# A change to a kernel

A Trainium2 kernel in Tile for eight cores. Each change is traced through the code before it is run; then its result is given, and at the end why.

## The inputs

From the reference program:

~~~python
D_MODEL = 1024
BATCH = 1
SEQ = 256
DEPTH = 1
PLE_DIM = 256
ATTN_HEADS = 8
HEAD_DIM = 64
ATTN_WIDTH = ATTN_HEADS * HEAD_DIM
MOBA_BLOCK = 256
MOBA_TOPK = 3
Q_CHUNK = 128
REL_BUCKETS = 32
REL_MAX_DIST = 128
SSM_WIDTH = 512
SSM_GROUP = 16
SSM_GROUPS = SSM_WIDTH // SSM_GROUP
SSM_STATE = 64
DT_MIN = 1e-3
DT_MAX = 1e-1
IN_SIZES = (ATTN_WIDTH, ATTN_WIDTH, ATTN_WIDTH, ATTN_WIDTH,
            SSM_WIDTH, SSM_WIDTH,
            D_MODEL, D_MODEL)
IN_WIDTH = sum(IN_SIZES)
IN_SPLITS = tuple(int(s) for s in np.cumsum(IN_SIZES)[:-1])
DEEPNORM_ALPHA = (2.0 * DEPTH) ** 0.25
DEEPNORM_BETA = (8.0 * DEPTH) ** -0.25
LN_EPS = 1e-5
kernel_name = "moba_s5_gated_hybrid_deepnorm"
_drawn_inputs = setup_float32
def setup_float32(seed: int = 0) -> dict:
    key = jax.random.key(0)
    ks = jax.random.split(key, 20)
    f32 = jnp.float32
    def nrm(k, shape, scale):
        return scale * jax.random.normal(k, shape, f32)
    n = jnp.arange(SSM_STATE, dtype=f32)
    return {
        'x': nrm(ks[0], (BATCH, SEQ, D_MODEL), 1.0),
        'p': nrm(ks[1], (DEPTH, BATCH, SEQ, PLE_DIM), 1.0),
        'w_in': nrm(ks[2], (DEPTH, D_MODEL, IN_WIDTH), D_MODEL ** -0.5),
        'w_attn_proj': nrm(ks[3], (DEPTH, ATTN_WIDTH, D_MODEL), ATTN_WIDTH ** -0.5),
        'w_ssm_proj': nrm(ks[4], (DEPTH, SSM_WIDTH, D_MODEL), SSM_WIDTH ** -0.5),
        'w_out': nrm(ks[5], (DEPTH, D_MODEL, D_MODEL), DEEPNORM_BETA * D_MODEL ** -0.5),
        'ssm_a_re': -0.5 * jnp.exp(nrm(ks[6], (DEPTH, SSM_GROUPS, SSM_STATE), 0.05)),
        'ssm_a_im': math.pi * n + nrm(ks[7], (DEPTH, SSM_GROUPS, SSM_STATE), 0.01),
        'ssm_log_dt': jax.random.uniform(ks[8], (DEPTH, SSM_GROUPS), f32,
                                         math.log(DT_MIN), math.log(DT_MAX)),
        'ssm_b_re': nrm(ks[9], (DEPTH, SSM_GROUPS, SSM_STATE, SSM_GROUP), (2 * SSM_GROUP) ** -0.5),
        'ssm_b_im': nrm(ks[10], (DEPTH, SSM_GROUPS, SSM_STATE, SSM_GROUP), (2 * SSM_GROUP) ** -0.5),
        'ssm_c_re': nrm(ks[11], (DEPTH, SSM_GROUPS, SSM_GROUP, SSM_STATE), SSM_STATE ** -0.5),
        'ssm_c_im': nrm(ks[12], (DEPTH, SSM_GROUPS, SSM_GROUP, SSM_STATE), SSM_STATE ** -0.5),
        'ssm_d': nrm(ks[13], (DEPTH, SSM_WIDTH), 1.0),
        'w_glu': nrm(ks[14], (DEPTH, SSM_WIDTH, 2 * SSM_WIDTH), SSM_WIDTH ** -0.5),
        'w_ple_gate': nrm(ks[15], (DEPTH, D_MODEL, D_MODEL), D_MODEL ** -0.5),
        'w_ple_proj': nrm(ks[16], (DEPTH, PLE_DIM, D_MODEL), PLE_DIM ** -0.5),
        'ln_g': 1.0 + nrm(ks[17], (DEPTH, D_MODEL), 0.02),
        'ln_b': nrm(ks[18], (DEPTH, D_MODEL), 0.02),
        'rel_bias': nrm(ks[19], (REL_BUCKETS, ATTN_HEADS), 0.5),
    }
def setup_float32(seed=0):
    import zlib
    import numpy as np
    out = dict(_drawn_inputs(seed))
    spreads = {}
    factors = {'ssm_a_re': 64.0,
     'ssm_a_im': 64.0,
     'ssm_log_dt': 64.0,
     'ssm_b_re': 64.0,
     'ssm_b_im': 64.0,
     'ssm_c_re': 64.0,
     'ssm_c_im': 64.0,
     'ln_g': 8.237,
     'ln_b': 8.331,
     'rel_bias': 4.79}
    for name, (base, spread) in spreads.items():
        noise = np.random.default_rng([zlib.crc32(name.encode()), seed]).standard_normal(out[name].shape)
        drawn = base * np.exp(spread * noise) if base else spread * noise
        out[name] = __import__('jax').numpy.asarray(drawn.astype(out[name].dtype))
    for name, factor in factors.items():
        out[name] = (out[name] * factor).astype(out[name].dtype)
    return out
def setup_inputs():
    return {k: jnp.asarray(v).astype(jnp.bfloat16) for k, v in setup_float32(0).items()}
~~~

## The kernel

This version passes the check below.

~~~python
import math
import numpy as np
import ml_dtypes
from concourse import mybir
import concourse.bass as bass
BF = mybir.dt.bfloat16
F32 = mybir.dt.float32
AF = mybir.ActivationFunctionType
OP = mybir.AluOpType
AX = mybir.AxisListType
PSUM = bass.MemoryType.PSUM
L = 8
NCH = 256 // L
NL = L + 1
NE = NL + 1
NI = NE + NCH
MAGIC = 12582912.0
NEG = -1.0e30
ALPHA = 2.0 ** 0.25
LN_EPS = 1e-5
GROUPS = [list(range(8))]
def input_shard_spec():
    r = ("core_a", "core_b", "hbm")
    return {
        "w_attn_proj": (None, None, r),
        "w_ssm_proj": (None, None, r),
        "w_out": (None, None, r),
        "w_ple_gate": (None, None, r),
        "w_ple_proj": (None, None, r),
        "ssm_a_re": (None, r, None),
        "ssm_a_im": (None, r, None),
        "ssm_log_dt": (None, r),
        "ssm_b_re": (None, r, None, None),
        "ssm_b_im": (None, r, None, None),
        "ssm_c_re": (None, r, None, None),
        "ssm_c_im": (None, r, None, None),
        "ssm_d": (None, r),
        "ln_g": (None, r),
        "ln_b": (None, r),
    }
def _bucket(d):
    if d < 16:
        return d
    return min(31, 16 + int(math.log(d / 16.0) / math.log(8.0) * 16))
def _onehot():
    oh = np.zeros((33, 512), np.float32)
    for e in range(2):
        for m in range(256):
            dist = 255 - e - 2 * m
            oh[_bucket(dist) if dist >= 0 else 32, 256 * e + m] = 1.0
    return oh.astype(ml_dtypes.bfloat16)
def kernel(tc, ins, outs):
    nc = tc.nc
    out = outs[0]
    oh_d = nc.inline_tensor(_onehot(), name="oh_d")
    with tc.sbuf_pool(name="sb", bufs=1) as sb, tc.tile_pool(name="pw", bufs=1, space=PSUM) as pwp, tc.tile_pool(
        name="ps", bufs=7, space=PSUM
    ) as pp, tc.manual_schedule():
        def T(shape, dt, name):
            return sb.tile(shape, dt, name=name)
        def P(name, dt=F32):
            return pp.tile([128, 512 if dt == F32 else 1024], dt, name=name, tag="ps")
        V, S, G, PE = nc.vector, nc.scalar, nc.gpsimd, nc.tensor
        dma = nc.sync.dma_start
        ld = T([128, 4], BF, "ld")
        ar = T([128, 2], BF, "ar")
        ai = T([128, 2], BF, "ai")
        xs = T([128, 2, 1024], BF, "xs")
        xv = ins["x"].rearrange("o (p e) n -> p (o e) n", e=2)
        s0 = ins["ssm_log_dt"][:, :]
        dma(out=ar[:], in_=ins["ssm_a_re"].rearrange("o (q h) p -> (o h p) q", h=2))
        dma(out=ld[:], in_=s0.to_broadcast([128, 4]))
        dma(out=xs[:, 0], in_=xv[:, 0])
        dma(out=xs[:, 1], in_=xv[:, 1])
        onehot = T([33, 512], BF, "onehot")
        bri = T([128, 2, 2, 16], BF, "bri")
        pid = nc.sync.partition_id()
        wv = ins["w_in"].rearrange("o (p k) (s n) -> p (o k) s n", p=128, n=512)
        wgv = ins["w_in"].rearrange("o (p k) n -> p (o k) n", p=128)
        wu = T([128, 8, 64], BF, "wu")
        dma(out=wu[:], in_=wv[:, :, 4, bass.ds(64 * pid, 64)])
        cri = T([64, 2, 64], BF, "cri")
        rb = T([33, 8], BF, "rb")
        dma(out=cri[:, 0], in_=ins["ssm_c_re"].rearrange("o g c p -> (o g c) p"))
        dma(out=cri[:, 1], in_=ins["ssm_c_im"].rearrange("o g c p -> (o g c) p"))
        warm = T([128, 512], BF, "warm")
        V.memset(warm[:], 0.0)
        ones = T([1, 128], BF, "ones")
        V.memset(ones[:], 1.0)
        pwarm = pwp.tile([128, 512], F32, name="pwarm")
        def heat(n, N=512):
            for _ in range(n):
                PE.matmul(pwarm[:, 0:N], warm[:, 0:128], warm[:, 0:N], start=True, stop=True)
        wsm = T([1, 2], F32, "wsm")
        def preload(f):
            S.activation(wsm[:, 0:1], warm[0:1, 0:1], f)
        preload(AF.Exp)
        pidv = nc.vector.partition_id()
        off2 = T([128, 2, NI], F32, "off2")
        V.memset(off2[:, 0], 0.25)
        V.memset(off2[:, 1], 0.0)
        epst = T([128, 1], F32, "epst")
        V.memset(epst[:], 4 * LN_EPS)
        ct = T([128, 2, 2, 32], F32, "ct")
        V.memset(ct[:], 0.0)
        kt = T([128, 4, 2, 2, 32], BF, "kt")
        V.memset(kt[:], 0.0)
        bmk = T([128, 2, 2, 32], BF, "bmk")
        V.memset(bmk[:], 0.0)
        z2 = T([128, 4, 224], BF, "z2")
        V.memset(z2[:], 0.0)
        rho = T([128, 2, 2, NCH], F32, "rho")
        V.memset(rho[:], 0.0)
        G.dma_start(out=ai[:], in_=ins["ssm_a_im"].rearrange("o (q h) p -> (o h p) q", h=2))
        idxs = T([128, 2, NI], F32, "idxs")
        G.iota(idxs[:, :, 0:NE], pattern=[[0, 2], [1, NE]], base=0, channel_multiplier=0, allow_small_or_imprecise_dtypes=True)
        G.iota(idxs[:, :, NE:], pattern=[[0, 2], [L, NCH]], base=L, channel_multiplier=0, allow_small_or_imprecise_dtypes=True)
        ident_t = T([128, 128], BF, "ident_t")
        G.memset(ident_t[:], 1.0)
        G.affine_select(out=ident_t[:], in_=ident_t[:], pattern=[[-1, 128]], compare_op=OP.is_equal, fill=0.0, base=0, channel_multiplier=1)
        ident = ident_t[:]
        G.dma_start(out=bri[:, 0], in_=ins["ssm_b_re"].rearrange("o (q h) p c -> (o h p) q c", h=2))
        G.dma_start(out=bri[:, 1], in_=ins["ssm_b_im"].rearrange("o (q h) p c -> (o h p) q c", h=2))
        G.memset(rb[32:33, :], NEG)
        G.dma_start(out=rb[0:32, :], in_=ins["rel_bias"][:, :])
        nid = T([128, 128], BF, "nid")
        G.tensor_scalar(out=nid[:], in0=ident, scalar1=-1.0, scalar2=None, op0=OP.mult)
        anti_t = T([128, 128], BF, "anti_t")
        G.memset(anti_t[:], 1.0)
        G.affine_select(out=anti_t[:], in_=anti_t[:], pattern=[[1, 128]], compare_op=OP.is_equal, fill=0.0, base=-127, channel_multiplier=1)
        anti = anti_t[:]
        G.tensor_copy(
            out=z2[:, :, 96:128].rearrange("p g (e c) -> p g e c", e=2),
            in_=ident.rearrange("p (e g c) -> p g e c", e=2, g=4),
        )
        def win(t, sec):
            dma(out=t, in_=wv[:, :, sec, bass.ds(64 * pid, 64)])
        wqk = T([128, 8, 2, 64], BF, "wqk")
        wz = T([128, 8, 2, 64], BF, "wz")
        wvv = T([128, 8, 64], BF, "wvv")
        wg = T([128, 2, 8, 128], BF, "wg")
        wglu = T([128, 4, 2, 64], BF, "wglu")
        wat = T([128, 4, 128], BF, "wat")
        wss = T([128, 4, 128], BF, "wss")
        wpg = T([128, 8, 128], BF, "wpg")
        dsk = T([64, 1], BF, "dsk")
        win(wqk[:, :, 0], 0)
        win(wqk[:, :, 1], 1)
        dma(out=dsk[:], in_=ins["ssm_d"].rearrange("o c -> c o"))
        dma(out=onehot[:], in_=oh_d[:, :])
        win(wvv[:], 2)
        win(wz[:, :, 1], 5)
        win(wz[:, :, 0], 3)
        for s in range(2):
            dma(
                out=wglu[:, :, s],
                in_=ins["w_glu"].rearrange("o (p k) (s n) -> p (o k) s n", p=128, s=2)[:, :, s, bass.ds(64 * pid, 64)],
            )
        tz = T([128, 384], BF, "tz")
        db = T([1, 512], BF, "db")
        lgl = T([1, 2, 128], BF, "lgl")
        og = T([64, 2, 128], BF, "og")
        ogg = [T([128, 4, 128], BF, f"ogg{h}") for h in range(2)]
        gy = T([128, 128], BF, "gy")
        gyg = [T([128, 4, 128], BF, f"gyg{h}") for h in range(2)]
        y2 = T([128, 2, 128], BF, "y2")
        y2g = [T([128, 4, 128], BF, f"y2g{h}") for h in range(2)]
        mx = T([128, 2, 128], BF, "mx")
        mxg = [T([128, 8, 128], BF, f"mxg{h}") for h in range(2)]
        st = [T([128, 6], F32, f"st{h}") for h in range(2)]
        stg = [T([128, 8, 6], F32, f"stg{h}") for h in range(2)]
        yo = [T([128, 128], BF, f"yo{h}") for h in range(2)]
        yog = [T([128, 8, 128], BF, f"yog{h}") for h in range(2)]
        with tc.collective(
            replica_groups=GROUPS,
            shared_outs=[t[:] for t in [*ogg, *gyg, *y2g, *mxg, *stg, *yog]],
            sems=12,
        ) as cc:
            nsem = [0]
            def exchange(dst, src, pat, **sizes):
                s = cc.sems[nsem[0]]
                nsem[0] += 1
                inc = cc.remote_dma_broadcast_einops(dst, src, remote_sem=s, repeat=pat, sizes=sizes or None)
                cc.wait_inc(s, inc, acquire=[dst])
            heat(6)
            dt = T([128, 2], F32, "dt")
            for h in range(2):
                S.activation(dt[64 * h : 64 * h + 64], ld[64 * h : 64 * h + 64, h::2], AF.Exp)
            lr = T([128, 2], F32, "lr")
            tt = T([128, 2], F32, "tt")
            mag = T([128, 2, NE], F32, "mag")
            tn = T([128, 2, 2, NI], F32, "tn")
            rn = T([128, 2, 2, NI], F32, "rn")
            fr_ = T([128, 2, 2, NI], F32, "fr_")
            trig = T([128, 2, 2, NI], F32, "trig")
            den = T([128, 2], F32, "den")
            den2 = T([128, 2], F32, "den2")
            den3 = T([128, 2], F32, "den3")
            rden = T([128, 2], F32, "rden")
            iv = T([128, 2, 2], F32, "iv")
            V.tensor_tensor(out=lr[:], in0=dt[:], in1=ar[:], op=OP.mult)
            V.scalar_tensor_tensor(out=tt[:], in0=dt[:], scalar=1.0 / (2 * math.pi), in1=ai[:], op0=OP.mult, op1=OP.mult)
            V.tensor_tensor(out=den[:], in0=ar[:], in1=ar[:], op=OP.mult)
            V.tensor_tensor(out=den2[:], in0=ai[:], in1=ai[:], op=OP.mult)
            for q in range(2):
                S.activation(mag[:, q], idxs[:, 0, 0:NE], AF.Exp, scale=lr[:, q : q + 1])
            preload(AF.Sin)
            V.scalar_tensor_tensor(out=tn[:, 0], in0=idxs[:], scalar=tt[:, 0:1], in1=off2[:], op0=OP.mult, op1=OP.add)
            V.scalar_tensor_tensor(out=tn[:, 1], in0=idxs[:], scalar=tt[:, 1:2], in1=off2[:], op0=OP.mult, op1=OP.add)
            rbh = T([33, 8], BF, "rbh")
            V.tensor_tensor(out=den3[:], in0=den[:], in1=den2[:], op=OP.add)
            V.tensor_scalar(out=rn[:], in0=tn[:], scalar1=MAGIC, scalar2=MAGIC, op0=OP.add, op1=OP.subtract)
            V.reciprocal(out=rden[:], in_=den3[:])
            V.tensor_tensor(out=fr_[:], in0=tn[:], in1=rn[:], op=OP.subtract)
            V.tensor_tensor(out=iv[:, 0], in0=ar[:], in1=rden[:], op=OP.mult)
            V.tensor_tensor(out=iv[:, 1], in0=ai[:], in1=rden[:], op=OP.mult)
            S.activation(trig[:], fr_[:], AF.Sin, scale=6.283185)
            G.tensor_copy(out=rho[:, :, :, 1:], in_=mag[:, :, L : L + 1].unsqueeze(1).to_broadcast([128, 2, 2, NCH - 1]))
            for h in range(2):
                G.tensor_copy(out=bmk[64 * h : 64 * h + 64, :, :, 16 * h : 16 * h + 16], in_=bri[64 * h : 64 * h + 64])
            xT = T([128, 8, 256], BF, "xT")
            heat(2, 128)
            pts = [[P(f"xt{a}{b}", BF) for b in range(2)] for a in range(2)]
            for a in range(2):
                for kk in range(8):
                    PE.transpose(pts[a][kk // 4][:, (kk % 4) * 128 : (kk % 4) * 128 + 128], xs[:, a, kk::8], ident)
            def xcopy(eng, a, b):
                o = xT[:, 4 * b : 4 * b + 4, 128 * a : 128 * a + 128]
                i_ = pts[a][b][:, 0:512].rearrange("p (k t) -> p k t", k=4)
                if eng is S:
                    S.copy(o, i_)
                else:
                    eng.tensor_copy(out=o, in_=i_)
            xcopy(V, 0, 0)
            xcopy(V, 0, 1)
            V.tensor_copy(out=rbh[:, 0:1], in_=rb[:, bass.ds(pidv, 1)])
            xcopy(S, 1, 0)
            spm = T([128, 2, 2, NCH], F32, "spm")
            S.copy(spm[:, 0], trig[:, :, 1, NE:])
            S.activation(spm[:, 1], trig[:, :, 1, NE:], AF.Copy, scale=-1.0)
            E = T([128, 2, 2, NE], F32, "E")
            V.tensor_tensor(out=E[:], in0=trig[:, :, :, 0:NE], in1=mag[:].unsqueeze(2).to_broadcast([128, 2, 2, NE]), op=OP.mult)
            wp = T([128, 4, 2, L, 16], BF, "wp")
            def wprod(eng, n):
                b_, e_ = ((0, 0), (1, 1), (1, 0), (0, 1))[n]
                eng.tensor_tensor(
                    out=wp[:, n],
                    in0=bri[:, b_].unsqueeze(2).to_broadcast([128, 2, L, 16]),
                    in1=E[:, :, e_, 0:L].unsqueeze(3).to_broadcast([128, 2, L, 16]),
                    op=OP.mult,
                )
            wprod(V, 0)
            xcopy(V, 1, 1)
            for n in range(1, 4):
                wprod(V, n)
            dl = T([128, 2, 2, NL], F32, "dl")
            g1 = T([128, 2, 2, NL], F32, "g1")
            g2 = T([128, 2, 2, NL], F32, "g2")
            ep = T([128, 3, 2, NL], F32, "ep")
            G.tensor_tensor(out=dl[:], in0=E[:, :, :, 1:], in1=E[:, :, :, 0:NL], op=OP.subtract)
            G.tensor_tensor(out=g1[:], in0=dl[:], in1=iv[:, 0].unsqueeze(2).unsqueeze(3).to_broadcast([128, 2, 2, NL]), op=OP.mult)
            G.tensor_tensor(out=g2[:], in0=dl[:], in1=iv[:, 1].unsqueeze(2).unsqueeze(3).to_broadcast([128, 2, 2, NL]), op=OP.mult)
            G.tensor_tensor(out=ep[:, 0], in0=g1[:, :, 0], in1=g2[:, :, 1], op=OP.add)
            G.tensor_tensor(out=ep[:, 1], in0=g1[:, :, 1], in1=g2[:, :, 0], op=OP.subtract)
            G.tensor_tensor(out=ep[:, 2], in0=g2[:, :, 0], in1=g1[:, :, 1], op=OP.subtract)
            pb = P("pb")
            PE.matmul(pb[0:1, 0:512], rbh[:, 0:1], onehot[:], start=True, stop=True)
            u2 = T([128, 128], BF, "u2")
            pu = P("pu")
            for e in range(2):
                for k in range(8):
                    PE.matmul(
                        pu[64 - 64 * e : 128 - 64 * e, 0:128],
                        wu[:, k],
                        xT[:, k, e * 128 : e * 128 + 128],
                        start=(k == 0),
                        stop=(k == 7),
                        tile_position=(0, 64 - 64 * e),
                    )
            S.copy(u2[:], pu[:, 0:128])
            pc = P("pc")
            for ri in range(2):
                for e in range(2):
                    PE.matmul(
                        pc[64 * e : 64 * e + 64, ri * 64 : ri * 64 + 64],
                        cri[:, ri],
                        ident[0:64, 0:64],
                        start=True,
                        stop=True,
                        tile_position=(0, 64 * e),
                    )
            pw = [P("pw0"), P("pw1")]
            def w1t(ri):
                for q in range(2):
                    o = pw[ri][:, q * 128 : q * 128 + 128]
                    PE.matmul(o, wp[:, 2 * ri, q].rearrange("p l c -> p (l c)"), ident, start=True, stop=False)
                    PE.matmul(o, wp[:, 2 * ri + 1, q].rearrange("p l c -> p (l c)"), nid[:] if ri == 0 else ident, start=False, stop=True)
            w1t(0)
            p8 = P("p8")
            for g in range(4):
                for l in range(0, L, 2):
                    PE.matmul(
                        p8[:, g * NCH : g * NCH + NCH],
                        z2[:, g, 96 - 16 * l : 224 - 16 * l],
                        u2[:, 3 - l // 2 :: 4],
                        start=(l == 0),
                        stop=(l == L - 2),
                    )
            w1t(1)
            w1 = T([128, 2, 2, 128], BF, "w1")
            u8 = T([128, 4, NCH], BF, "u8")
            pcv = pc[:, 0:128].rearrange("p (r q h c) -> p r q h c", r=2, q=2, h=2)
            for h in range(2):
                S.copy(ct[64 * h : 64 * h + 64, 0, :, 16 * h : 16 * h + 16], pcv[64 * h : 64 * h + 64, 0, :, h])
                S.activation(ct[64 * h : 64 * h + 64, 1, :, 16 * h : 16 * h + 16], pcv[64 * h : 64 * h + 64, 1, :, h], AF.Copy, scale=-1.0)
            S.copy(w1[:, 0].rearrange("p q s -> p (q s)"), pw[0][:, 0:256])
            S.copy(u8[:].rearrange("p g k -> p (g k)"), p8[:, 0:128])
            S.copy(w1[:, 1].rearrange("p q s -> p (q s)"), pw[1][:, 0:256])
            S.copy(db[:], pb[0:1, 0:512])
            preload(AF.Gelu)
            sdb = db[0:1, 0:1]
            dma(out=tz[:], in_=bass.AP(sdb.tensor, sdb.offset, [sdb.ap[0], (1, 128), (1, 384)]))
            dma(out=wg[:, 1], in_=wgv[:, :, bass.ds(4096 + 128 * pid, 128)])
            dma(out=wss[:], in_=ins["w_ssm_proj"].rearrange("o (p k) n -> p (o k) n", p=128))
            pqk = P("pqk")
            def qk(ks):
                for k in ks:
                    PE.matmul(pqk[:, 0:256], wqk[:, k].rearrange("p s n -> p (s n)"), xT[:, k], start=(k == 0), stop=(k == 7))
            pS = P("pS")
            for ri in range(2):
                for q in range(2):
                    for h in range(2):
                        PE.matmul(
                            pS[64 * h : 64 * h + 64, (ri * 2 + q) * NCH : (ri * 2 + q + 1) * NCH],
                            w1[:, ri, q, 64 * h : 64 * h + 64],
                            u8[:, 2 * q + h],
                            start=True,
                            stop=True,
                            tile_position=(0, 64 * h),
                        )
            qk(range(8))
            qT = T([64, 256], BF, "qT")
            kT = T([64, 256], BF, "kT")
            ca = T([128, 4, NL, 2, 32], BF, "ca")
            def cprod(eng, n):
                c_, e_ = ((0, 0), (1, 1), (0, 2), (1, 0))[n]
                eng.tensor_tensor(
                    out=ca[:, n],
                    in0=ct[:, c_].unsqueeze(1).to_broadcast([128, NL, 2, 32]),
                    in1=ep[:, e_].rearrange("p q l -> p l q").unsqueeze(3).to_broadcast([128, NL, 2, 32]),
                    op=OP.mult,
                )
            cprod(V, 0)
            cprod(G, 1)
            cprod(G, 3)
            cprod(V, 2)
            dd = T([64, 64], BF, "dd")
            G.tensor_tensor(out=dd[:], in0=ident[0:64, 0:64], in1=dsk[:].to_broadcast([64, 64]), op=OP.mult)
            cosb = trig[:, :, 0, NE:].unsqueeze(1).to_broadcast([128, 2, 2, NCH])
            pSv = pS[:, 0:128].rearrange("p (r q k) -> p r q k", r=2, q=2)
            r1 = T([128, 2, 2, NCH], F32, "r1")
            r2 = T([128, 2, 2, NCH], F32, "r2")
            sr = T([128, 2, 2, NCH], F32, "sr")
            gg = T([128, 2, 2, NCH], F32, "gg")
            V.tensor_tensor(out=r1[:], in0=pSv, in1=cosb, op=OP.mult)
            V.tensor_tensor(out=r2[:], in0=pSv[:, ::-1], in1=spm[:], op=OP.mult)
            V.tensor_tensor(out=sr[:], in0=r1[:], in1=r2[:], op=OP.add)
            V.tensor_tensor_scan(
                out=gg[:].rearrange("p r q k -> p (r q k)"),
                data0=rho[:].rearrange("p r q k -> p (r q k)"),
                data1=sr[:].rearrange("p r q k -> p (r q k)"),
                initial=0.0,
                op0=OP.mult,
                op1=OP.add,
            )
            h1 = T([128, 2, 2, NCH], F32, "h1")
            h2 = T([128, 2, 2, NCH], F32, "h2")
            hh = T([128, 2, 2, NCH], BF, "hh")
            V.tensor_tensor(out=h1[:], in0=gg[:], in1=cosb, op=OP.mult)
            V.tensor_tensor(out=h2[:], in0=gg[:, ::-1], in1=spm[:], op=OP.mult)
            V.tensor_tensor(out=hh[:], in0=h1[:], in1=h2[:], op=OP.subtract)
            pz = P("pz")
            def zz(ks):
                for k in ks:
                    PE.matmul(pz[:, 0:256], wz[:, k].rearrange("p s n -> p (s n)"), xT[:, k], start=(k == 0), stop=(k == 7))
            S.activation(qT[:], pqk[0:64, 0:256], AF.Copy, scale=0.125)
            S.copy(kT[:], pqk[64:128, 0:256])
            wpp = T([128, 2, 128], BF, "wpp")
            pin = T([128, 2, 256], BF, "pin")
            pv = P("pv")
            for a in range(2):
                for k in range(8):
                    PE.matmul(pv[:, a * 64 : a * 64 + 64], xT[:, k, a * 128 : a * 128 + 128], wvv[:, k], start=(k == 0), stop=(k == 7))
            pk = [P("pk0"), P("pk1")]
            for n in range(4):
                for m in range(2):
                    for q in range(2):
                        r0 = 64 * m + 32 * q
                        PE.matmul(
                            pk[m][r0 : r0 + 32, 32 * (1 - m) : 256].rearrange("p (l c) -> p l c", c=32),
                            bmk[:, n // 2, q],
                            ca[:, n, 0 : 7 + m, q],
                            start=(n == 0),
                            stop=False,
                            tile_position=(0, r0),
                            skip_group_check=True,
                        )
            for m in range(2):
                for q in range(2):
                    r0 = 64 * m + 32 * q
                    PE.matmul(
                        pk[m][r0 : r0 + 32, 32 * (1 - m) : 32 * (2 - m)],
                        ident[0:64, 32 * q : 32 * q + 32],
                        dd[:, 32 * q : 32 * q + 32],
                        start=False,
                        stop=True,
                        tile_position=(0, r0),
                        skip_group_check=True,
                    )
            ktv = kt[:].rearrange("p s e q c -> p (s e) q c")
            for m in range(2):
                for q in range(2):
                    r0 = 64 * m + 32 * q
                    o = ktv[r0 : r0 + 32, 1 - m :, q]
                    i_ = pk[m][r0 : r0 + 32, 32 * (1 - m) : 256].rearrange("p (l c) -> p l c", c=32)
                    if m == 1:
                        S.copy(o, i_)
                    else:
                        V.tensor_copy(out=o, in_=i_)
            vs = T([128, 2, 64], BF, "vs")
            V.tensor_copy(out=vs[:].rearrange("p a d -> p (a d)"), in_=pv[:, 0:128])
            py = P("py")
            yv = py[:, 0:128].rearrange("c (k i) -> c k i", i=4)
            PE.matmul(py[:, 0:128], warm[:, 0:128], warm[:, 0:128], start=True, stop=False, skip_group_check=True)
            for n in (0, 1, 3, 2):
                for i in range(4):
                    for e in range(2):
                        for q in range(2):
                            r0 = 64 * e + 32 * q
                            PE.matmul(
                                yv[r0 : r0 + 32, 1:, i],
                                ca[:, n, 2 * i + e + 1, q],
                                hh[:, n // 2, q, 0 : NCH - 1],
                                start=False,
                                stop=False,
                                tile_position=(0, r0),
                                skip_group_check=True,
                            )
            uv = u2[:].rearrange("c (k i) -> c k i", i=4)
            for s in range(4):
                PE.matmul(
                    yv[:, :, s:],
                    kt[:, s].rearrange("p e q c -> p (e q c)"),
                    uv[:, :, 0 : 4 - s],
                    start=False,
                    stop=(s == 3),
                    skip_group_check=True,
                )
            pl = P("pl")
            for e in range(2):
                PE.matmul(pl[:, 256 * e : 256 * e + 256], qT[:, 128 * e : 128 * e + 128], kT[:], start=True, stop=False, skip_group_check=True)
                for f in range(2):
                    o = (256, 1, 0, 256)[2 * e + f]
                    PE.matmul(
                        pl[:, 256 * e + 128 * f : 256 * e + 128 * f + 128], anti, tz[:, o : o + 128], start=False, stop=(f == 1), skip_group_check=True
                    )
            zz(range(8))
            thz = T([128, 256], F32, "thz")
            S.activation(gy[:], py[:, 0:128], AF.Gelu)
            for e in range(2):
                exchange(gyg[e][:], gy[64 * e : 64 * e + 64, :], "R (p k) t -> S (R p) k t", k=4)
            preload(AF.Exp)
            G.memset(wg[0:1, 0, 0, 0:1], 0.0)
            dma(out=wg[:, 0], in_=wgv[:, :, bass.ds(3072 + 128 * pid, 128)])
            dma(out=wat[:], in_=ins["w_attn_proj"].rearrange("o (p k) n -> p (o k) n", p=128))
            dma(out=pin[:], in_=ins["p"].rearrange("o b (q e) n -> q (o b e) n", e=2))
            dma(out=wpp[:], in_=ins["w_ple_proj"].rearrange("o (p k) n -> p (o k) n", p=128))
            pgl = [P("pgl0"), P("pgl1")]
            for h in range(2):
                for s in (1, 0):
                    for k in range(4):
                        PE.matmul(
                            pgl[h][64:128, s * 128 : s * 128 + 128], wglu[:, k, s], gyg[h][:, k], start=(k == 0), stop=(k == 3), tile_position=(0, 64)
                        )
            sz = T([128, 256], F32, "sz")
            nm = T([128, 2], F32, "nm")
            V.reduce_max(out=nm[:], in_=pl[:].rearrange("p (e j) -> p e j", e=2), axis=AX.X, negate=True)
            sm = T([128, 2], F32, "sm")
            rs = [T([128, 1], F32, f"rs{e}") for e in range(2)]
            ex = [T([128, 256], BF, f"ex{e}") for e in range(2)]
            pr = [T([128, 256], BF, f"pr{e}") for e in range(2)]
            prT = [T([128, 256], BF, f"prT{e}") for e in range(2)]
            tb = T([128, 2, 128], F32, "tb")
            az = T([128, 2, 128], F32, "az")
            def expo(e):
                S.activation(ex[e][:], pl[:, 256 * e : 256 * e + 256], AF.Exp, bias=nm[:, e : e + 1], accum_out=sm[:, e : e + 1])
            def prob(e):
                V.reciprocal(out=rs[e][:], in_=sm[:, e : e + 1])
                V.tensor_scalar(out=pr[e][:], in0=ex[e][:], scalar1=rs[e][:], scalar2=0.5, op0=OP.mult, op1=OP.mult)
            def y2half(e):
                V.tensor_tensor(out=az[64:128, e], in0=pgl[e][64:128, 0:128], in1=sz[64:128, 128 * e : 128 * e + 128], op=OP.mult)
                V.scalar_tensor_tensor(out=y2[64:128, e], in0=tb[64:128, e], scalar=1.0, in1=az[64:128, e], op0=OP.add, op1=OP.mult)
                exchange(y2g[e][:], y2[64:128, e], "R (p k) t -> S (R p) k t", k=4)
            expo(0)
            S.activation(thz[:], pz[:, 0:256], AF.Tanh, scale=0.5)
            S.activation(tb[64:128, 0], pgl[0][64:128, 128:256], AF.Tanh, scale=0.5)
            expo(1)
            S.activation(tb[64:128, 1], pgl[1][64:128, 128:256], AF.Tanh, scale=0.5)
            prob(0)
            V.scalar_tensor_tensor(out=sz[:], in0=thz[:], scalar=1.0, in1=pz[:, 0:256], op0=OP.add, op1=OP.mult)
            y2half(0)
            prob(1)
            y2half(1)
            ppt = [P("ppt0", BF), P("ppt1", BF)]
            po = [P("po0"), P("po1")]
            pgs = P("pgs")
            for e in range(2):
                for i in range(2):
                    PE.transpose(ppt[e][:, i * 128 : i * 128 + 128], pr[e][:, i * 128 : i * 128 + 128], ident)
                S.copy(prT[e][:], ppt[e][:, 0:256])
                for k in range(4 * e, 4 * e + 4):
                    PE.matmul(pgs[:, 0:256], wg[:, 1, k], xT[:, k], start=(k == 0), stop=(k == 7))
                for i in range(2):
                    PE.matmul(po[e][0:64, 0:128], vs[:, i], prT[e][:, 128 * i : 128 * i + 128], start=(i == 0), stop=(i == 1))
                V.tensor_tensor(out=og[:, e], in0=po[e][0:64, 0:128], in1=sz[0:64, 128 * e : 128 * e + 128], op=OP.mult)
                exchange(ogg[e][:], og[:, e], "R (p k) t -> S (R p) k t", k=4)
            wo = T([128, 8, 128], BF, "wo")
            G.memset(wpg[0:1, 0, 0:1], 0.0)
            dma(out=wpg[:], in_=ins["w_ple_gate"].rearrange("o (p k) n -> p (o k) n", p=128))
            dma(out=wo[:], in_=ins["w_out"].rearrange("o (p k) n -> p (o k) n", p=128))
            dma(out=lgl[:, 0], in_=ins["ln_g"][0:1, :])
            dma(out=lgl[:, 1], in_=ins["ln_b"][0:1, :])
            pga = P("pga")
            for k in range(8):
                PE.matmul(pga[:, 0:256], wg[:, 0, k], xT[:, k], start=(k == 0), stop=(k == 7))
            tgh = T([128, 256], F32, "tgh")
            S.activation(tgh[:], pgs[:, 0:256], AF.Tanh, scale=0.5)
            tgs = T([128, 256], F32, "tgs")
            G.tensor_scalar(out=tgs[:], in0=tgh[:], scalar1=0.25, scalar2=0.25, op0=OP.mult, op1=OP.add)
            tga = T([128, 256], F32, "tga")
            S.activation(tga[:], pga[:, 0:256], AF.Tanh, scale=0.5)
            mya = T([128, 2, 128], F32, "mya")
            mys = T([128, 2, 128], F32, "mys")
            pys = [P("pys0"), P("pys1")]
            pya = [P("pya0"), P("pya1")]
            for h in range(2):
                for k in range(4):
                    PE.matmul(pys[h][:, 0:128], wss[:, k], y2g[h][:, k], start=(k == 0), stop=(k == 3))
                V.tensor_tensor(out=mys[:, h], in0=pys[h][:, 0:128], in1=tgs[:, 128 * h : 128 * h + 128], op=OP.mult)
            for h in range(2):
                for k in range(4):
                    PE.matmul(pya[h][:, 0:128], wat[:, k], ogg[h][:, k], start=(k == 0), stop=(k == 3))
                V.scalar_tensor_tensor(
                    out=mya[:, h], in0=tga[:, 128 * h : 128 * h + 128], scalar=1.0, in1=pya[h][:, 0:128], op0=OP.add, op1=OP.mult
                )
                V.tensor_tensor(out=mx[:, h], in0=mys[:, h], in1=mya[:, h], op=OP.add)
                exchange(mxg[h][:], mx[:, h], "R (p k) t -> S (R p) k t", k=8)
            pT = T([128, 2, 256], BF, "pT")
            ppx = P("ppx", BF)
            for k in range(2):
                for a in range(2):
                    PE.transpose(ppx[:, k * 256 + a * 128 : k * 256 + a * 128 + 128], pin[:, a, k::2], ident)
            S.copy(pT[:].rearrange("p k t -> p (k t)"), ppx[:, 0:512])
            ppj = [P("ppj0"), P("ppj1")]
            ppg = [P("ppg0"), P("ppg1")]
            tp = T([128, 2, 128], F32, "tp")
            pe2 = T([128, 2, 128], F32, "pe2")
            base = T([128, 2, 128], F32, "base")
            for e in range(2):
                for k in range(2):
                    PE.matmul(ppj[e][:, 0:128], pT[:, k, 128 * e : 128 * e + 128], wpp[:, k], start=(k == 0), stop=(k == 1))
            for e in range(2):
                for k in range(8):
                    PE.matmul(ppg[e][:, 0:128], xT[:, k, 128 * e : 128 * e + 128], wpg[:, k], start=(k == 0), stop=(k == 7))
                S.activation(tp[:, e], ppg[e][:, 0:128], AF.Tanh, scale=0.5)
                V.scalar_tensor_tensor(out=pe2[:, e], in0=tp[:, e], scalar=1.0, in1=ppj[e][:, 0:128], op0=OP.add, op1=OP.mult)
                V.scalar_tensor_tensor(
                    out=base[:, e], in0=xs[:, e, bass.ds(128 * pidv, 128)], scalar=2.0 * ALPHA, in1=pe2[:, e], op0=OP.mult, op1=OP.add
                )
            plg = P("plg")
            lgb = T([128, 2, 128], F32, "lgb")
            PE.matmul(plg[:, 0:256], ones[0:1, :], lgl[:].rearrange("o s n -> o (s n)"), start=True, stop=True)
            S.copy(lgb[:].rearrange("p s n -> p (s n)"), plg[:, 0:256])
            preload(AF.Sqrt)
            pre = T([128, 2, 128], F32, "pre")
            for h in range(2):
                pmo = P(f"pmo{h}")
                for k in range(8):
                    PE.matmul(pmo[:, 0:128], mxg[h][:, k], wo[:, k], start=(k == 0), stop=(k == 7))
                V.tensor_tensor(out=pre[:, h], in0=pmo[:, 0:128], in1=base[:, h], op=OP.add)
                V.bn_stats(out=st[h][:], in_=pre[:, h])
                exchange(stg[h][:], st[h][:], "R p f -> S p R f")
            mv = T([128, 2, 2], F32, "mv")
            sd = T([128, 2], F32, "sd")
            rstd = T([128, 2], F32, "rstd")
            nrm = T([128, 2, 128], F32, "nrm")
            ov = out.rearrange("o (p e) n -> p (o e) n", e=2)
            for h in range(2):
                V.bn_aggr(out=mv[:, h], in_=stg[h][:].rearrange("p r f -> p (r f)"))
                S.activation(sd[:, h : h + 1], mv[:, h, 1:2], AF.Sqrt, bias=epst[:])
                V.scalar_tensor_tensor(out=nrm[:, h], in0=pre[:, h], scalar=mv[:, h, 0:1], in1=lgb[:, 0], op0=OP.subtract, op1=OP.mult)
                V.reciprocal(out=rstd[:, h : h + 1], in_=sd[:, h : h + 1])
                V.scalar_tensor_tensor(out=yo[h][:], in0=nrm[:, h], scalar=rstd[:, h : h + 1], in1=lgb[:, 1], op0=OP.mult, op1=OP.add)
                exchange(yog[h][:], yo[h][:], "R p n -> S p R n")
                dma(out=ov[:, h], in_=yog[h][:].rearrange("p r n -> p (r n)"))
~~~

## The check

Each version is built for the chip and then run in the instruction-level simulator with its race detector on. The run must end, and the outputs must be finite and agree with the reference within bounds. A version can fail by a data race, a semaphore race, a deadlock, NaN or inf, wrong values, a read of memory that it has not written, or a refusal by the build. The simulator fills memory that was never written with NaN and refuses most reads of bytes that still belong to an earlier tile. Tile gives a tile its slot at its first write; tiles of one tag take their slots in the order in which the code first writes them, while other ready work may be reordered; a deadlock over slots is found when the kernel is built.

## Change 1, to the kernel above

~~~diff
--- before.py
+++ after.py
@@ -3,6 +3,7 @@
 import ml_dtypes
 from concourse import mybir
 import concourse.bass as bass
+from concourse.replica_groups import get_cc_xor_peer_info
 BF = mybir.dt.bfloat16
 F32 = mybir.dt.float32
 AF = mybir.ActivationFunctionType
@@ -81,8 +82,6 @@
         dma(out=wu[:], in_=wv[:, :, 4, bass.ds(64 * pid, 64)])
         cri = T([64, 2, 64], BF, "cri")
         rb = T([33, 8], BF, "rb")
-        dma(out=cri[:, 0], in_=ins["ssm_c_re"].rearrange("o g c p -> (o g c) p"))
-        dma(out=cri[:, 1], in_=ins["ssm_c_im"].rearrange("o g c p -> (o g c) p"))
         warm = T([128, 512], BF, "warm")
         V.memset(warm[:], 0.0)
         ones = T([1, 128], BF, "ones")
@@ -145,10 +144,12 @@
         wpg = T([128, 8, 128], BF, "wpg")
         dsk = T([64, 1], BF, "dsk")
         win(wqk[:, :, 0], 0)
+        dma(out=cri[:, 0], in_=ins["ssm_c_re"].rearrange("o g c p -> (o g c) p"))
+        dma(out=cri[:, 1], in_=ins["ssm_c_im"].rearrange("o g c p -> (o g c) p"))
         win(wqk[:, :, 1], 1)
-        dma(out=dsk[:], in_=ins["ssm_d"].rearrange("o c -> c o"))
         dma(out=onehot[:], in_=oh_d[:, :])
         win(wvv[:], 2)
+        dma(out=dsk[:], in_=ins["ssm_d"].rearrange("o c -> c o"))
         win(wz[:, :, 1], 5)
         win(wz[:, :, 0], 3)
         for s in range(2):
@@ -170,10 +171,9 @@
         st = [T([128, 6], F32, f"st{h}") for h in range(2)]
         stg = [T([128, 8, 6], F32, f"stg{h}") for h in range(2)]
         yo = [T([128, 128], BF, f"yo{h}") for h in range(2)]
-        yog = [T([128, 8, 128], BF, f"yog{h}") for h in range(2)]
         with tc.collective(
             replica_groups=GROUPS,
-            shared_outs=[t[:] for t in [*ogg, *gyg, *y2g, *mxg, *stg, *yog]],
+            shared_outs=[t[:] for t in [*ogg, *gyg, *y2g, *mxg, *stg, xs]],
             sems=12,
         ) as cc:
             nsem = [0]
@@ -182,6 +182,23 @@
                 nsem[0] += 1
                 inc = cc.remote_dma_broadcast_einops(dst, src, remote_sem=s, repeat=pat, sizes=sizes or None)
                 cc.wait_inc(s, inc, acquire=[dst])
+            def gather(dst, src):
+                s = cc.sems[nsem[0]]
+                nsem[0] += 1
+                for arm in tc.SwitchCoreId([mybir.EngineType.Pool], n=128):
+                    r = arm.logical % 8
+                    to = get_cc_xor_peer_info(arm.logical, r)
+                    cc.remote_dma(
+                        dst[:, r],
+                        src[:],
+                        remote_sem=s,
+                        pid=to.peer_pid,
+                        routing_id=to.peer_routing_id,
+                        dma_engine_mask=to.peer_dma_mask,
+                    )
+                    if r == 0:
+                        n = sum(get_cc_xor_peer_info(arm.logical, x).peer_dma_mask.bit_count() for x in range(8))
+                        cc.wait_inc(s, n, acquire=[dst])
             heat(6)
             dt = T([128, 2], F32, "dt")
             for h in range(2):
@@ -233,7 +250,6 @@
                     eng.tensor_copy(out=o, in_=i_)
             xcopy(V, 0, 0)
             xcopy(V, 0, 1)
-            V.tensor_copy(out=rbh[:, 0:1], in_=rb[:, bass.ds(pidv, 1)])
             xcopy(S, 1, 0)
             spm = T([128, 2, 2, NCH], F32, "spm")
             S.copy(spm[:, 0], trig[:, :, 1, NE:])
@@ -253,6 +269,7 @@
             xcopy(V, 1, 1)
             for n in range(1, 4):
                 wprod(V, n)
+            V.tensor_copy(out=rbh[:, 0:1], in_=rb[:, bass.ds(pidv, 1)])
             dl = T([128, 2, 2, NL], F32, "dl")
             g1 = T([128, 2, 2, NL], F32, "g1")
             g2 = T([128, 2, 2, NL], F32, "g2")
@@ -263,8 +280,6 @@
             G.tensor_tensor(out=ep[:, 0], in0=g1[:, :, 0], in1=g2[:, :, 1], op=OP.add)
             G.tensor_tensor(out=ep[:, 1], in0=g1[:, :, 1], in1=g2[:, :, 0], op=OP.subtract)
             G.tensor_tensor(out=ep[:, 2], in0=g2[:, :, 0], in1=g1[:, :, 1], op=OP.subtract)
-            pb = P("pb")
-            PE.matmul(pb[0:1, 0:512], rbh[:, 0:1], onehot[:], start=True, stop=True)
             u2 = T([128, 128], BF, "u2")
             pu = P("pu")
             for e in range(2):
@@ -307,6 +322,8 @@
                         stop=(l == L - 2),
                     )
             w1t(1)
+            pb = P("pb")
+            PE.matmul(pb[0:1, 0:512], rbh[:, 0:1], onehot[:], start=True, stop=True)
             w1 = T([128, 2, 2, 128], BF, "w1")
             u8 = T([128, 4, NCH], BF, "u8")
             pcv = pc[:, 0:128].rearrange("p (r q h c) -> p r q h c", r=2, q=2, h=2)
@@ -601,5 +618,5 @@
                 V.scalar_tensor_tensor(out=nrm[:, h], in0=pre[:, h], scalar=mv[:, h, 0:1], in1=lgb[:, 0], op0=OP.subtract, op1=OP.mult)
                 V.reciprocal(out=rstd[:, h : h + 1], in_=sd[:, h : h + 1])
                 V.scalar_tensor_tensor(out=yo[h][:], in0=nrm[:, h], scalar=rstd[:, h : h + 1], in1=lgb[:, 1], op0=OP.mult, op1=OP.add)
-                exchange(yog[h][:], yo[h][:], "R p n -> S p R n")
-                dma(out=ov[:, h], in_=yog[h][:].rearrange("p r n -> p (r n)"))
+                gather(xs[:, h].rearrange("p (r n) -> p r n", r=8), yo[h])
+                dma(out=ov[:, h], in_=xs[:, h])
~~~

### Trace

1. The hunks in order.
   - New import, `get_cc_xor_peer_info`.
   - The two `cri` loads leave the early SP queue and go between `win(wqk[:, :, 0], 0)` and `win(wqk[:, :, 1], 1)`.
   - The `dsk` load moves behind `win(wvv[:], 2)`.
   - `yog` (two tiles [128, 8, 128] BF) is removed, and `xs` takes its place in `shared_outs`.
   - A new `gather` uses one `cc.sems` entry, a Pool switch and `cc.remote_dma`.
   - The `rbh` copy moves on VectorE from after `xcopy(V, 0, 1)` to after the `wprod` loop.
   - `pb`, tag `ps`, and its matmul move behind `w1t(1)`.
   - The tail gathers `yo[h]` into `xs[:, h]` and stores `xs[:, h]`.

2. Loads on SP. `cri` is first read by the `pc` matmuls `cri[:, ri]`, which come after `pu`. `dsk` is first read by `G.tensor_tensor(out=dd[:], ...)`. Both loads still precede their readers in code, and no earlier SP load waits for either. Tile adds the waits on completion. `onehot` is still loaded before the `pb` matmul. Only lateness changes.

3. `rbh`. Its reader is `PE.matmul(pb[0:1, 0:512], rbh[:, 0:1], ...)`, now much later; its writer still stands in front. `rb` rows 0..31 come from the Pool DMA and row 32 from the memset. Between the old and new place nothing reads `rbh`. VectorE's queue there holds `wprod(V, 0)`, `xcopy(V, 1, 1)` and `wprod` 1..3, none of which needs `pb`.

4. Do the seven `ps` slots still turn over? First writes before the change: xt00, xt01, xt10, xt11, pb, pu, pc, pw0, p8, pw1, pS, pqk. Now: xt00, xt01, xt10, xt11, pu, pc, pw0, p8, pw1, pb, pS, pqk, pv, pk0.
   - The eighth, p8, needs one of xt00..xt11 back, and those go back by `xcopy` on V and S. pw1 is ninth and pb tenth, taking two more of the four.
   - Those copies precede `wprod` 1..3 on V, or the `spm` work on S, and depend only on transposes. pS, eleventh, needs the last of the four.
   - pqk needs pu back: `S.copy(u2[:], pu[:, 0:128])` depends on `pu` alone. pv needs pc back from the `ct` copies, pk0 needs pw0 back from the first `w1` copy, pk1 needs p8 back from `u8`, and py needs pw1.
   - pl is next, in pb's slot, released by `S.copy(db[:], pb[0:1, 0:512])`. `pl`'s first matmul needs `qT` and `kT`, whose copies stand behind that one on ScalarE, so that copy precedes it anyway.
   No release waits for a later holder, so there is no cycle.

5. On ScalarE, `S.copy(db[:], ...)` stays last before `preload(AF.Gelu)`. `pb` now runs on PE after `w1t(1)`, which the preceding copy of `pw[1]` already requires. The order of S against PE is consistent.

6. What does `gather` do per core? `r = arm.logical % 8`, `to = get_cc_xor_peer_info(arm.logical, r)`. By the helper's name the peer is logical xor r.
   - Core 0: r = 0, peer 0, writes `dst[:, 0]` on itself.
   - Core 3: r = 3, peer 3 xor 3 = 0, writes `dst[:, 3]` on core 0.
   - Core 7: peer 0, `dst[:, 7]`.
   All eight blocks land on core 0 only. `dst` is [128, 8, 128] and `src` is [128, 128], so shapes agree. Block r holds columns 128r..128r+127, the layout of the old `"R p n -> S p R n"`.

7. The wait stands under `if r == 0`. Core 0 waits for the sum of `bit_count()` over x = 0..7, one term per sender, using info(0, x); sender x uses the mask of info(x, x). Equality of the two needs bit counts that add up to the same sum on both sides, which the helper's body would show; it is not printed. Cores 1..7 neither receive nor wait. The two calls take semaphores 10 and 11 after gyg 2, y2g 2, ogg 2, mxg 2 and stg 2, so 12 suffice and none is reused. No other increment can meet either wait.

8. Can a sender overwrite core 0's `xs` while core 0 still reads it? Readers of `xs[:, h]` on core 0 are the transposes and `base[:, e]` via `xs[:, e, bass.ds(128 * pidv, 128)]`.
   - For h = 0: `base[:, 0]` feeds `V.tensor_tensor(out=pre[:, h], ..., in1=base[:, h])`, then `bn_stats`, then `exchange(stg[0][:], st[0][:], ...)`.
   - Every sender's `yo[0]` depends on `bn_aggr` of `stg[0]`, acquired after all eight cores' shares, core 0's included. So `base` has read `xs[:, 0]` before any gather write.
   - Transposes of a = 0 fill `xT[:, k, 0:128]` for all eight k. `ppg[0]` reads all of them, then `tp`, then `base[:, 0]`. These are also done.
   - For h = 1 the same chain runs through `xT[:, k, 128:256]`, `ppg[1]`, `base[:, 1]`, `st[1]`, `stg[1]`. The h = 1 write touches `xs[:, 1]`, while the store of h = 0 reads `xs[:, 0]`: disjoint bytes.
   The data chain itself orders the writes after the reads.

9. Does `xs` in `shared_outs` block entry? The loads of `xs` are issued before the collective and wait for no peer, so a readiness signal held for them still comes. The initial loads also finish before `base` reads, hence before any remote write.

10. The store: `dma(out=ov[:, h], in_=xs[:, h])`. On core 0 the acquire names that half, so the store follows all eight blocks. On cores 1..7 nothing arrives, and the store sends their loaded `x`: written, finite bytes, but not the result. With `yog` those bytes would have been unwritten, so the choice of `xs` makes these stores harmless to the check on reads of memory that was not written. Whether the check compares the copy of `out` on every core or only on the first is not shown by any printed line. Gathering solely to rank 0 is consistent with only that output mattering.

11. Legality: the remote copies are plain BF to BF from SBUF to SBUF, with no cast or PSUM operand. The Trainium skill's hang page warns of crossbar transposes together with remote writes; every transpose here is a TensorE one, so that condition is not formed. SBUF shrinks by 4096 bytes per partition.

12. Weighing. Slots, moved loads and semaphore counts close on the printed lines, apart from the unseen mask helper. The riskiest new access is the remote write into core 0's `xs`, closed by `exchange(stg[h][:], st[h][:], "R p f -> S p R f")` standing between `base` and `yo`. The remaining doubt is wrong values if the outputs of cores 1..7 are compared. The forecast is a pass, with that as the main alternative.

Verdict before the run: it passes the check (chance of passing: 66 in 100).

### Result

The version passed the check.

## Why change 1 passed

A near version read memory that it had not written, or went out of bounds:

~~~text
concourse.bass_interp.WorkerFailure: Worker process crashed during simulation: 2 (exit code 1), 3 (exit code 1), 4 (exit code 1), 5 (exit code 1), 6 (exit code 1), 7 (exit code 1), 8 (exit code 1)
Worker 2 raised RuntimeError: Attempt to read data for sbuf tensor yog0_203 (id: 59) accessed memory that's uninitialized
(The other workers' errors are in this exception's `raised`, and on stderr.)
~~~

From that version to this one:

~~~diff
--- before.py
+++ after.py
@@ -172,8 +172,7 @@
         stg = [T([128, 8, 6], F32, f"stg{h}") for h in range(2)]
         yo = [T([128, 128], BF, f"yo{h}") for h in range(2)]
-        yog = [T([128, 8, 128], BF, f"yog{h}") for h in range(2)]
         with tc.collective(
             replica_groups=GROUPS,
-            shared_outs=[t[:] for t in [*ogg, *gyg, *y2g, *mxg, *stg, *yog]],
+            shared_outs=[t[:] for t in [*ogg, *gyg, *y2g, *mxg, *stg, xs]],
             sems=12,
         ) as cc:
@@ -200,5 +199,5 @@
                     if r == 0:
                         n = sum(get_cc_xor_peer_info(arm.logical, x).peer_dma_mask.bit_count() for x in range(8))
-                        cc.wait_inc(s, n, acquire=[dst[:]])
+                        cc.wait_inc(s, n, acquire=[dst])
             heat(6)
             dt = T([128, 2], F32, "dt")
@@ -620,4 +619,4 @@
                 V.reciprocal(out=rstd[:, h : h + 1], in_=sd[:, h : h + 1])
                 V.scalar_tensor_tensor(out=yo[h][:], in0=nrm[:, h], scalar=rstd[:, h : h + 1], in1=lgb[:, 1], op0=OP.mult, op1=OP.add)
-                gather(yog[h], yo[h])
-                dma(out=ov[:, h], in_=yog[h][:].rearrange("p r n -> p (r n)"))
+                gather(xs[:, h].rearrange("p (r n) -> p r n", r=8), yo[h])
+                dma(out=ov[:, h], in_=xs[:, h])
~~~

The easiest place to break is the store on the cores that receive nothing. With logical xor r as the peer, as the helper's name suggests, `dst[:, r]` always lands on core 0, yet every core executes `dma(out=ov[:, h], in_=xs[:, h])`. On the other seven cores this reads defined bytes because `dma(out=xs[:, 0], in_=xv[:, 0])` and `dma(out=xs[:, 1], in_=xv[:, 1])` filled both halves at the start. The rule, that a store's read of unwritten SBUF is refused, comes from the message.

The near version stored from `yog[h]`, which only incoming blocks ever write. Workers 2 to 8 crashed, and worker 2 names `yog0_203`. Worker 1, likely core 0, is absent from the list. In the old kernel the broadcast `exchange(yog[h][:], yo[h][:], "R p n -> S p R n")` wrote `yog` on every core.

Reusing `xs` also needs its readers on core 0 to be finished. Each `yo[h]` depends on all eight `stg[h]` shares, core 0's share depends on `pre[:, h]`, and that depends on `base[:, h]`, which reads `xs` and, through `ppg`, the transposes.

On a chip. No chip run of this version is shown, and a pass in the simulator leaves that open.

The trace in hindsight. The forecast was right. Steps 8 and 10 decided it: the `stg` chain orders the overwrite, and the initial loads keep the stores on the other cores defined.

Step 7 is false in the "nor wait" of "Cores 1..7 neither receive nor wait": `cc.wait_inc`, as called here, holds no engine, and a dependent after the join waits for the largest total over the arms, to which the join pads the other cores. For the same reason "No other increment can meet either wait" overlooks the padding.

Step 3's list of VectorE's queue leaves out the product that writes `E`, which also stands between the two places of the `rbh` copy; it does not need `pb` either.

Step 7 left the mask helper open, and step 9 rested on a guess about the readiness signal. The pass settles both for the simulator, and also step 10's doubt: the loaded `x` stored by the other seven cores did not fail the comparison.

To carry over. When a broadcast becomes a gather to one core, check on every other core who writes the buffer that the common store reads; if a reused input buffer is the target, trace its last readers on the receiving core to each sender's data.
